# A change to a kernel

A Trainium2 kernel in Tile. Each change is traced through the code before it is run; then its result is given, and at the end why.

## The inputs

From the reference program:

~~~python
D_MODEL = 2048
BATCH = 1
SEQ = 128
DEPTH = 2
DEC_BATCH = 1
DEC_SEQ = 128
PAST_LEN = 128
GRID_W = 64
N_MIXERS = 2
N_HYENA = (DEPTH + 1) // 2
N_RET = DEPTH // 2
D_FF = 4 * D_MODEL
EPS = 1e-6
HYENA_ORDER = 2
FILTER_BANDS = 16
FILTER_EMB = 1 + 2 * FILTER_BANDS
FILTER_WIDTH = 64
DECAY_FAST_PCT = 0.3
DECAY_SLOW_PCT = 1.5
DECAY_TARGET = 1e-2
MIN_DECAY = math.log(DECAY_TARGET) / DECAY_SLOW_PCT
MAX_DECAY = math.log(DECAY_TARGET) / DECAY_FAST_PCT
RET_HEADS = 8
RET_DK = D_MODEL // RET_HEADS
RET_DV = 2 * D_MODEL // RET_HEADS
RET_CHUNK = 128
ROPE_BASE = 10000.0
kernel_name = "hyena_retnet_prefix_dit_step"
~~~

The reference program's inputs, by name, type and shape:

~~~text
x_prompt: float32 [1, 128, 2048]
x_sample: float32 [1, 128, 2048]
state_ret: float32 [1, 1, 2, 8, 256, 512]
c: float32 [1, 2048]
c_ctx: float32 [2048]
w_ada: float32 [2, 2048, 12288]
b_ada: float32 [2, 12288]
norm_g: float32 [2, 2, 2048]
final_g: float32 [2048]
hy_w_in: float32 [1, 2048, 6144]
hy_b_in: float32 [1, 6144]
hy_conv_w: float32 [1, 3, 6144]
hy_conv_b: float32 [1, 6144]
hy_f_w1: float32 [1, 33, 64]
hy_f_b1: float32 [1, 64]
hy_f_w2: float32 [1, 64, 64]
hy_f_b2: float32 [1, 64]
hy_f_w3: float32 [1, 64, 64]
hy_f_b3: float32 [1, 64]
hy_f_freq: float32 [1, 3, 64]
hy_f_wout: float32 [1, 64, 8192]
hy_f_skip: float32 [1, 2, 2048]
hy_w_out: float32 [1, 2048, 2048]
hy_b_out: float32 [1, 2048]
ret_w_qkvg: float32 [1, 2048, 12288]
ret_decay: float32 [1, 2, 8]
ret_gn_g: float32 [1, 4096]
ret_w_o: float32 [1, 4096, 2048]
mlp_w1: float32 [2, 2048, 8192]
mlp_w2: float32 [2, 8192, 2048]
~~~

## The kernel

This version passes the check below. Parts that the changes do not touch are left out, as marked.

~~~python
import math
from collections import deque
from contextlib import ExitStack
import numpy as np
import concourse.bass as bass
import concourse.tile as tile
from concourse import mybir
from concourse._compat import with_exitstack
F32 = mybir.dt.float32
F32R = mybir.dt.float32r
AF = mybir.ActivationFunctionType
ALU = mybir.AluOpType
PSUM = bass.MemoryType.PSUM
P = 128
D = 2048
KT = 16
EPS = 1e-6
# ... lines 18 to 27 stand in the diff
_n = 0
for _name, _cnt in (("b_in", 48), ("taps", 144), ("conv_b", 48), ("b_out", 16), ("norm_g", 64),
                    ("final_g", 16), ("gn_g", 32), ("b_ada", 192), ("c", 32), ("decay", 16), ("t", 1)):
    _COLS[_name] = (_n, _cnt)
    _n += _cnt
NCOL = _n
_HC = {"ident": 0, "ones": 128, "C": 256, "nS": 384, "C1": 512, "S": 640, "Ci": 768, "nSi": 896}
# ... lines 35 to 40 left out
    def tile(self, *a, **k):
        return self.pool.tile(*a, **k)
@with_exitstack
def hybrid_trunk_kernel(ctx: ExitStack, tc, a):
    nc = tc.nc
    V, S, T, G = nc.vector, nc.scalar, nc.tensor, nc.gpsimd
    ctx.enter_context(tc.manual_schedule())
    per = ctx.enter_context(tc.tile_pool(name="per", bufs=1))
    rawp = ctx.enter_context(tc.tile_pool(name="raw", bufs=NRAW))
    splp = ctx.enter_context(tc.tile_pool(name="spl", bufs=LOOK + 1))
# ... lines 51 to 58 stand in the diff
    xT = [per.tile([P, 2, 256], F32, name=f"xT{i}") for i in range(8)]
    def col(name, i, n=1):
        o = _COLS[name][0] + i
        return cols[:, o:o + n]
    def hcm(name):
        o = _HC[name]
        return hc[0][:, o:o + 128] if o < 256 else hc[1][:, o - 256:o - 128]
    def x_of(j):
        return xT[j // 2][:, j % 2, :]
# ... lines 68 to 77 left out
    modT = [per.tile([P, 6, KT, 2], F32, name=f"mod{l}") for l in range(2)]
    Amod = [per.tile([P, 2, KT, 2], F32, name=f"amod{l}") for l in range(2)]
    gbo = per.tile([P, KT, 2], F32, name="gbo")
    plan = []
    loads = []
    sums = deque()
    stream = {"dma": 0, "unit": 0, "live": 0, "look": LOOK}
    raws = {}
    uses = {}
    ready = deque()
    ada_state = {}
    halved = set()
    def key(u):
        if u[0] != "w":
            return u[1:5]
        return (u[1], u[2]) if u[1] in halved else u[1]
    def close_plan():
        seen = set()
        for u in plan:
# ... lines 97 to 100 left out
            if k not in seen:
                seen.add(k)
                if u[0] != "w":
                    src = a["w_ada"][k]
                else:
                    src = a[u[1][0]][u[1][1:]]
                    if u[1] in halved:
                        src = src[:, 1024 * u[2]:1024 * u[2] + 1024]
                loads.append((k, src))
    def dma_more():
        while stream["dma"] < len(loads) and stream["live"] < NRAW:
            k, src = loads[stream["dma"]]
            t = rawp.tile([P, 2048], F32, tag="raw", name="raw")
            nc.sync.dma_start(out=t[:, 0:src.shape[-1]], in_=src)
            raws[k] = t
            stream["dma"] += 1
            stream["live"] += 1
    def used(k):
        uses[k] -= 1
        if uses[k] == 0:
            del raws[k]
            stream["live"] -= 1
            dma_more()
    def ada_finish(l, v, half, ps):
        ks = slice(8 * half, 8 * half + 8)
        tr = nrm.tile([P, 8, 32], F32, tag="adatr", name="adatr")
        V.transpose(out=tr.rearrange("p k m -> p (k m)"), in_=ps)
# ... lines 128 to 142 left out
    def add_bias_out(j):
        x = x_of(j)
        for r in range(2):
            S.activation(out=x[:, r * 128:(r + 1) * 128], in_=x[:, r * 128:(r + 1) * 128], func=AF.Identity,
                         bias=gbo[:, j, r:r + 1], scale=1.0)
    def ada_state_of(u):
# ... lines 149 to 152 left out
        st_ = ada_state[k]
        st_["left"] -= 1
        return st_
    def ada_mm(st_, lhsT, rhs, last):
        if "ps" not in st_:
            st_["ps"] = pside.tile([P, 256], F32, tag="s", name="ada_ps")
# ... lines 159 to 179 left out
    def ada_pe(u):
        st_ = ada_state_of(u)
# ... lines 182 to 186 left out
    def ada_dve(u):
        st_ = ada_state_of(u)
        _, l, v, half, i, k, r = u
        w = raws[u[1:5]].rearrange("p (k c) -> p k c", k=2)
        kt = 2 * i + k
        if "acc" not in st_:
            while sums:
                sums.popleft()()
            st_["acc"] = adap.tile([P, 2, 1024], F32, tag="adaacc", name="adaacc")
        acc = st_["acc"][:, r]
        sc = cact[:, kt, r:r + 1]
# ... lines 198 to 204 left out
    def consume():
        if stream["unit"] >= len(plan):
            return False
        dma_more()
        if plan[stream["unit"]] is None:
            stream["unit"] += 1
            return True
        u = plan[stream["unit"]]
        stream["unit"] += 1
        if u[0] == "ap":
            ada_pe(u)
            return True
# ... lines 217 to 238 stand in the diff
            if callable(more):
                pending.append(more)
    def at(delay, f):
        clock["seq"] += 1
        side.append((clock["step"] + delay, clock["seq"], f))
        side.sort(key=lambda e: e[:2])
    def run_one():
        side.pop(0)[2]()
    def tick():
        clock["step"] += 1
        while side and side[0][0] <= clock["step"]:
# ... lines 250 to 253 left out
    def order(n, n_half, lead=LEAD):
        lead = min(lead, n) if n_half > 1 else 0
        return ([(t, h) for h in range(n_half) for t in range(lead)]
                + [(t, h) for t in range(lead, n) for h in range(n_half)])
    def products(acc, w, x, first, last):
        wh, wl = w
        T.matmul(acc, wh, x[:, 0:256], start=first, stop=False)
        T.matmul(acc, wh, x[:, 256:512], start=False, stop=False)
        T.matmul(acc, wl, x[:, 0:256], start=False, stop=last)
    def next_w():
# ... lines 264 to 272 stand in the diff
                accs[t] = pacc.tile([P, 256], F32, tag="acc", name="acc")
            elif t < FIRST // 2:
                bank = pacc.tile([P, 512], F32, tag="acc", name="acc2")
                clear(bank)
                accs[t], accs[t + FIRST // 2] = bank[:, 0:256], bank[:, 256:512]
                opens[t] = opens[t + FIRST // 2] = False
        def done(t):
            pending.append(lambda ev=evacs[t], acc=accs.pop(t): ev(acc))
        def step(t, hf):
# ... lines 282 to 294 stand in the diff
        def group(hf):
            ws_ = [(t, next_w()) for t in range(LEAD)]
            if hf == 0:
                for t, _ in ws_:
                    open_acc(t)
            for k in range(8):
                for t, (wh, wl) in ws_:
                    products(accs[t], (wh[:, k, :], wl[:, k, :]), act(hf * 8 + k), hf == 0 and k == 0,
                             hf == n_half - 1 and k == 7 and clear is None)
        if first is not None:
            for t, hf in todo[:FIRST]:
                first(t)
# ... lines 307 to 310 left out
            todo = todo[FIRST + LEAD:]
        elif mid is not None:
            todo = todo[LEAD:]
# ... lines 314 to 322 left out
            todo = todo[LEAD:]
        for t, hf in todo:
            step(t, hf)
    def gemm_v(act, ev):
        accs = [pacc.tile([P, 512], F32, tag="acc", name="accv") for _ in range(2)]
        for i in range(8):
            while not ready:
                consume()
            _, wh, wl = ready.popleft()
            wh, wl = (w.rearrange("p (k c) n -> p k (c n)", k=2) for w in (wh, wl))
            for k in range(2):
                x = act(2 * i + k)
                first, last = i == 0 and k == 0, i == 7 and k == 1
                for r in range(2):
                    hi, lo = (x[:, o + r * 128:o + (r + 1) * 128] for o in (0, 256))
# ... lines 338 to 345 left out
    def fill():
        if stream["unit"] < len(plan) and plan[stream["unit"]] is not None and plan[stream["unit"]][0] == "ap":
            consume()
    def top_up():
        while len(ready) < stream["look"] and consume():
            pass
    sq_acc = [None]
    def warm(func):
        t = nrm.tile([P, 1], F32, tag="warm", name="warm")
        S.activation(out=t, in_=eps, func=func)
    def residual(l, vec, j, acc, last):
        x = x_of(j)
        for r in range(2):
# ... lines 359 to 366 stand in the diff
            S.activation(out=sq_acc[0], in_=x_of(0), func=AF.Square)
            return
        sq = nrm.tile([P, 256], F32, tag="sq", name="sq")
        if j == 15:
            V.tensor_tensor(out=sq, in0=x_of(j), in1=x_of(j), op=ALU.mult)
        else:
            S.activation(out=sq, in_=x_of(j), func=AF.Square)
        if j < 15:
            V.tensor_tensor(out=sq_acc[0], in0=sq_acc[0], in1=sq, op=ALU.add)
        else:
            sq_acc.append(sq)
    def rstd_a():
        ps = pside.tile([P, 2], F32, tag="s", name="ms_ps")
# ... lines 380 to 385 left out
        S.activation(out=rt, in_=ps, func=AF.Sqrt, bias=eps)
# ... lines 387 to 398 left out
    def norm_mod(l, h, pool):
# ... lines 400 to 402 left out
        rstd = rstd_b(dg)
        for _ in range(FILL):
            fill()
        tiles = []
        norm_tiles(l, h, rstd, pool, NORM_SEQ[0], tiles)
        def mid():
# ... lines 409 to 461 stand in the diff
        return out + extra[j:] + main[len(main) - tail:]
    def ada(l, vs, n_pe, lead=0):
        out = []
        for half in range(2):
            for v in vs:
                for i in range(8):
                    if (i + 1) * n_pe // 8 > i * n_pe // 8 or (half == 0 and v == vs[0] and i < lead):
                        out.append(("ap", l, v, half, i))
                    else:
                        out += [("ad", l, v, half, i, k, r) for k in range(2) for r in range(2)]
                if n_pe < 8:
                    out += [None] * 4
        return out
    def mlp_plan(l):
        out = []
        for q in range(4):
            out += ws("w1", lambda t, h: (("w1", l, 16 * q + t), h), 16, 2)
            out += ws("w2", lambda t, h: (("w2", l, q, t), h), 16, 2)
        return out
    def wo_plan(g):
        return [("w", ("w_o", g, t // 2), t % 2) for t in range(16)]
    ret_plan = [[], []]
    for h in range(8):
        for lo, n in ((0, 4), (4, 4), (8, 4)):
            if lo == 4:
                ret_plan[h > 2] += [("w", ("w_qkvg", h, 4 + i // 2), i % 2) for i in range(8)]
            else:
                ret_plan[h > 2] += ws("w_qkvg", lambda t, hf: (("w_qkvg", h, lo + t), hf), n, 2)
# ... lines 490 to 498 stand in the diff
            plan += first[n:FIRST + LEAD]
            n = FIRST
        plan.append(u)
# ... lines 502 to 510 stand in the diff
        plan += main[:LEAD if n else 0] + extra[:n] + weave(main[LEAD if n else 0:], extra[n:], 8 if n else 0, tail)
    close_plan()
    lg = per.tile([P, 16], F32, name="lg")
    kdec = per.tile([P, 16], F32, name="kdec")
    def log_decays():
        e = [nrm.tile([P, 16], F32, name=f"lge{i}") for i in range(4)]
        dec = col("decay", 0, 16)
        S.activation(out=e[0], in_=dec, func=AF.Abs)
        S.activation(out=e[0], in_=e[0], func=AF.Exp, scale=-1.0)
        V.tensor_scalar(out=e[1], in0=e[0], scalar1=2.0, scalar2=None, op0=ALU.add)
        V.reciprocal(e[1], e[1])
        V.tensor_tensor(out=e[1], in0=e[1], in1=e[0], op=ALU.mult)
        V.tensor_tensor(out=e[2], in0=e[1], in1=e[1], op=ALU.mult)
# ... lines 524 to 527 left out
        V.tensor_tensor(out=e[3], in0=e[3], in1=e[1], op=ALU.mult)
        V.tensor_scalar(out=e[0], in0=dec, scalar1=0.0, scalar2=None, op0=ALU.min)
        V.scalar_tensor_tensor(out=lg, in0=e[3], scalar=-2.0, in1=e[0], op0=ALU.mult, op1=ALU.add)
        for d in range(2):
            S.activation(out=kdec[:, 8 * d:8 * d + 8], in_=lg[:, 8 * d:8 * d + 8], func=AF.Exp,
                         scale=kcol[:, d:d + 1])
    with ExitStack() as hy:
        up = hy.enter_context(tc.tile_pool(name="hy_u", bufs=8))
# ... lines 536 to 545 left out
        S.dma_start(out=h3[64:65, :], in_=a["fsmall"][0:1, 326:454])
        S.dma_start(out=hc[0], in_=a["hc"][:, 0:256])
# ... lines 548 to 560 left out
        S.activation(out=cact.rearrange("p k r -> p (k r)"), in_=col("c", 0, 32), func=AF.Silu)
# ... lines 562 to 570 left out
        V.tensor_tensor(out=fb[0:64], in0=freq, in1=fbias, op=ALU.mult)
        hcur = [featT]
        def sin_layer(i):
# ... lines 574 to 576 left out
            S.activation(out=arg[0:64], in_=ps[0:64, 0:128], func=AF.Identity, scale=freq[:, i:i + 1],
                         bias=fb[0:64, i:i + 1])
# ... lines 579 to 590 left out
            dst = h3 if i == 2 else fl.tile([P, 128], F32, tag=f"hf{i}", name="hf")
# ... lines 592 to 613 left out
        rs0 = {}
# ... lines 615 to 624 left out
        h0 = []
        es = ExitStack()
        nt = es.enter_context(tc.tile_pool(name="nt0", bufs=4))
# ... lines 628 to 636 left out
        for u in range(16):
# ... lines 638 to 640 left out
            consume()
            if u in (0, 2):
                sin_layer(1 + u // 2)
            if u >= 4 and u % 3 != 1:
                filters()
            if 5 <= u < 9:
                for j in range(4):
                    square(4 * (u - 5) + j)
            if u == 11:
# ... lines 650 to 658 stand in the diff
        def clear_bank(bank):
            T.matmul(bank, row1[0:1, P:], win[0:1, 0:512], start=True, stop=False)
        def ahead(t):
            if 0 < t < FIRST - 2:
                filters()
            if t == FIRST - 2:
                stream["look"] = 1
            if t == FIRST - 1:
                stream["look"] = 0
                end = 32 + FIRST + LEAD
                while stream["unit"] < end:
# ... lines 670 to 676 stand in the diff
            stream["look"] = LOOK
            warm(AF.Sqrt)
# ... lines 679 to 697 stand in the diff
                         bias=col("b_in", n), scale=1.0)
            dst = xbs[b][:, part, i]
            t0 = hs.tile([P, 2, 128], F32, tag="cv", name="cv", bufs=2)
            S.activation(out=t0, in_=pj[:, :, 1:129], func=AF.Identity, scale=col("taps", 48 + n),
                         bias=col("conv_b", n))
            V.scalar_tensor_tensor(out=t0, in0=pj[:, :, 0:128], scalar=col("taps", n), in1=t0,
                                   op0=ALU.mult, op1=ALU.add)
            V.scalar_tensor_tensor(out=dst, in0=pj[:, :, 2:130], scalar=col("taps", 96 + n), in1=t0,
                                   op0=ALU.mult, op1=ALU.add)
            if part == 0 and i == 1:
                hy_queue(b)
        def hy_queue(b):
            xb = xbs[b]
            st = {"src": xb[:, 0]}
            def tr():
                ps = pside.tile([P, 2, 2, 128], F32, tag="s", name="vt_ps")
# ... lines 714 to 727 stand in the diff
                V.tensor_tensor(out=m[1], in0=ub, in1=kb, op=ALU.mult)
                V.tensor_tensor(out=m[0], in0=m[0], in1=m[1], op=ALU.subtract)
                V.tensor_tensor(out=m[1], in0=ua, in1=kb, op=ALU.mult)
                V.tensor_tensor(out=m[2], in0=ub, in1=ka, op=ALU.mult)
                V.tensor_tensor(out=m[1], in0=m[1], in1=m[2], op=ALU.add)
                st["y"] = (m[0], m[1])
            def inv(o):
                ps = pside.tile([P, 2, 2, 128], F32, tag="s", name="y_ps")
                ya, yb = st["y"]
                for i in range(2):
                    for r in range(2):
                        T.matmul(ps[:, i, r, :], ya[:, r, 128 * i:128 * i + 128], hcm("Ci"), start=True, stop=False)
                        T.matmul(ps[:, i, r, :], yb[:, r, 128 * i:128 * i + 128], hcm("nSi"), start=False, stop=True)
                z = hs.tile([P, 2, 2, 128], F32, tag="z", name="z", bufs=1)
                V.tensor_tensor(out=z, in0=ps, in1=xb[:, 1 + o], op=ALU.mult)
                st["src"] = z
            def fin():
                z = up.tile([P, 2, 512], F32R, tag="u", name="zt")
                src = st["src"].rearrange("p i r t -> p i (r t)")
# ... lines 747 to 769 stand in the diff
            up = es.enter_context(tc.tile_pool(name=f"mlp_u{l}", bufs=9))
            act, mid = norm_mod(l, 1, up)
            ms = es.enter_context(tc.tile_pool(name=f"mlp_s{l}", bufs=2))
            ma = es.enter_context(tc.tile_pool(name=f"mlp_m{l}", bufs=1))
            mT = [ma.tile([P, 2, 256], F32, name=f"mT{i}") for i in range(8)]
            for q in range(4):
                us = {}
                def evac(j, acc):
# ... lines 778 to 780 left out
                    S.activation(out=r, in_=acc, func=AF.Relu)
                    u = ms.tile([P, 256], F32, tag="uu", name="uu")
                    S.activation(out=u, in_=r, func=AF.Square)
                    return split_to(us[j // 2][:, j % 2], u)
                def evac2(j, acc):
                    m = mT[j // 2][:, j % 2]
                    if q == 0:
                        S.copy(m, acc)
# ... lines 789 to 797 stand in the diff
                flush(True)
            drain_side()
    at(40, log_decays)
    mlp(0)
    with ExitStack() as es:
        up = es.enter_context(tc.tile_pool(name="ret_u", bufs=6))
        act, mid = norm_mod(1, 0, up)
        rs = es.enter_context(tc.tile_pool(name="ret_s", bufs=1))
        rc = rs.tile([P, NRK], F32, name="rc")
# ... lines 807 to 812 left out
        def decay_mask(h):
            dt_ = up.tile([P, 1024], F32, tag="u", name="dmt")
            t = [dt_[:, 128 * d:128 * d + 128] for d in range(2)]
            for d in range(2):
                S.activation(out=t[d], in_=rm[:, 128 * d:128 * d + 128], func=AF.Exp,
                             scale=lg[:, 8 * d + h:8 * d + h + 1])
# ... lines 819 to 822 left out
        hd = {}
        yts = {}
        qdec = {}
        def q_decays(h):
            qdec[h] = rs.tile([P, 2, 2, 128], F32, tag="qdec", name="qdec")
            for g in range(2):
                for d in range(2):
                    S.activation(out=qdec[h][:, g, d], in_=rcm("q0" if d == 0 else "q1"), func=AF.Exp,
                                 scale=lg[:, 8 * d + h + g:8 * d + h + g + 1])
        def load_state(h, d):
            t = rs.tile([P, 2, 512], F32, tag="st", name="st")
            nc.gpsimd.dma_start(out=t, in_=a["state"][h, :, d].rearrange("p (q v) -> p q v", q=2))
            hd[h]["state", d] = t
# ... lines 836 to 842 stand in the diff
                S.activation(out=qk[:, 0, j], in_=acc, func=AF.Copy, scale=0.0625)
            else:
# ... lines 845 to 866 stand in the diff
            qk = s["qk"]
            x0, x1 = qk[:, :, 0, 128:256], qk[:, :, 1, 128:256]
            c, sn = (rcm(n).unsqueeze(1).broadcast_to([P, 2, 128]) for n in ("cos", "sin"))
            m = [rs.tile([P, 2, 128], F32, tag=f"rt{i}", name="rt") for i in range(3)]
            V.tensor_tensor(out=m[0], in0=x0, in1=c, op=ALU.mult)
            V.tensor_tensor(out=m[1], in0=x1, in1=sn, op=ALU.mult)
            V.tensor_tensor(out=m[2], in0=x0, in1=sn, op=ALU.mult)
            V.tensor_tensor(out=x0, in0=m[0], in1=m[1], op=ALU.subtract)
            V.tensor_tensor(out=m[1], in0=x1, in1=c, op=ALU.mult)
            V.tensor_tensor(out=x1, in0=m[2], in1=m[1], op=ALU.add)
        def scores(h):
            s = hd[h]
            qk = s["qk"]
            ps = pside.tile([P, 256], F32, tag="s", name="s_ps")
            for r in range(2):
# ... lines 882 to 891 stand in the diff
            for d in range(2):
                V.tensor_tensor(out=qd[:, d], in0=s["qk"][:, 1, :, 128:256],
                                in1=qdec[h - h % 2][:, h % 2, d].unsqueeze(1).broadcast_to([P, 2, 128]), op=ALU.mult)
            s["qd"] = qd
        def ktr(h):
            s = hd[h]
# ... lines 898 to 919 stand in the diff
            for q in range(2):
                T.matmul(s["y", 1], s["qd"][:, d, q, :], s["state", d][:, q, :], start=False, stop=(d == 1 and q == 1))
            if d == 0:
                load_state(h, 1)
            else:
                ystats(h, 1)
        def ystats(h, r):
            s = hd[h]
            if r == 0:
                s["mv"] = rs.tile([P, 2, 2], F32, tag="mv", name="mv", bufs=2)
            bs = rs.tile([P, 6], F32, tag="bs", name="bs", bufs=2)
            V.bn_stats(out=bs, in_=s["y", r])
            V.bn_aggr(out=s["mv"][:, r], in_=bs)
        def ynorm(h):
            s = hd[h]
            mv = s["mv"]
            rv = rs.tile([P, 2], F32, tag="rv", name="rv", bufs=2)
            S.activation(out=rv, in_=mv[:, :, 1], func=AF.Sqrt, bias=eps)
# ... lines 938 to 944 stand in the diff
        def ytr(h, half):
            s = hd[h]
            ps = pside.tile([P, 2, 2, 128], F32, tag="s", name="yt_ps")
            for i in range(2):
                for r in range(2):
                    jv = 2 * half + i
                    T.transpose(ps[:, i, r, :], s["yn"][:, r, 128 * jv:128 * jv + 128], hcm("ident"))
            yt = hp.tile([P, 2, 512], F32R, tag="h", name="yt") if h == 7 else \
                up.tile([P, 2, 512], F32R, tag="u", name="yt")
            for i in range(2):
                jv = 2 * half + i
                o = rs.tile([P, 256], F32, tag=f"rt{i}", name="o")
                V.scalar_tensor_tensor(out=o, in0=ps[:, i].rearrange("p r t -> p (r t)"),
                                       scalar=col("gn_g", 4 * h + jv), in1=s["sg"][:, jv], op0=ALU.mult, op1=ALU.mult)
                S.copy(yt[:, i, 0:256], o)
                at(1, lambda yt=yt, i=i, o=o: V.tensor_tensor(
                    out=yt[:, i, 256:512], in0=o, in1=yt[:, i, 0:256].bitcast(F32), op=ALU.subtract))
            at(1, lambda: yts.update({2 * h + half: yt}))
# ... lines 963 to 979 left out
    with tc.tile_pool(name="fin", bufs=4) as fp:
# ... lines 981 to 985 left out
def _consts():
# ... lines 987 to 998 left out
    inv = (10000.0 ** (-np.arange(64, dtype=np.float32) / np.float32(64))).astype(f)
# ... lines 1000 to 1023 left out
def _pack(i):
# ... lines 1025 to 1053 left out
    w_o = d["ret_w_o"][0].reshape(4, 8, 128, 8, 2, 128).transpose(0, 3, 2, 4, 1, 5).reshape(4, 8, 128, 2048)
    st = d["state_ret"].reshape(2, 8, 128, 2, 512).transpose(1, 2, 0, 3, 4).reshape(8, 128, 2, 1024)
# ... lines 1056 to 1060 left out
        "hy_w_in": _tiles(d["hy_w_in"][0], 16)[0], "hy_w_out": _tiles(d["hy_w_out"][0], 16)[0],
# ... lines 1062 to 1081 left out
~~~

## The check

Each version is built for the chip and then run in the instruction-level simulator with its race detector on. The run must end, and the outputs must be finite and agree with the reference within bounds. A version can fail by a data race, a semaphore race, a deadlock, NaN or inf, wrong values, a read of memory that it has not written, or a refusal by the build. The simulator fills memory that was never written with NaN and refuses most reads of bytes that still belong to an earlier tile. Tile gives a tile its slot at its first write; tiles of one tag take their slots in the order in which the code first writes them, while other ready work may be reordered; a deadlock over slots is found when the kernel is built. The race detector takes semaphore waits and drains, with what follows from them, as order. Queue order serves between TensorE's matmuls and transposes, except in the row-tile case below; on another engine it does not order a compute instruction's write after an earlier compute instruction's read, whatever the distance. It also counts as data races, when nothing orders them, two engines on one PSUM bank and 32-partition quadrant, reads included; two matmuls from different row tiles of one tiling mode into one bank and quadrant; and two Pool instructions in which different Q7 cores both read or both write the same 16 partitions, the cores being counted from each operand's start partition. A wait on an engine's compute instruction covers its earlier compute instructions. Most reads of SBUF or PSUM bytes last written under another tensor's name are refused, padding included.

## Change 1, to the kernel above

~~~diff
--- before.py
+++ after.py
@@ -18,10 +18,29 @@
 LOOK = 3
 NRAW = 5
 LEAD = 3
-FILL = 3
-NORM_SEQ = ("a0 c a1 a2 s c a3 s c w a4 s c a5 s c".split(), "a6 s w w c a7 s c s c s w".split())
+OLEAD = 4
+SKIP = 4
+FILL = 6
+NACC = 4
+N_HY = 5
+N_RET = 1
+HY_AT = (2, 4, 7, 9, 11, 13)
+D_SC = 3
+D_KT = 4
+D_Q = 5
+D_N = 2
+D_Y = 4
+D_YI = 7
+D_YN = 10
+D_YT = 12
+N_R34 = 2
+TAIL_RET = 8
+TAIL_HY = 12
+NORM_SEQ = ("M0 M1 A0 C0 M2 A1 C1 S0 M3 A2 C2 S1 M4 A3 C3 S2 W M5 A4 C4 S3 w M6 A5 C5 S4",
+            "W M7 A6 C6 S5 w W A7 C7 S6 w S7 W w")
 FIRST = 6
-FIRST_AT = 21
+NPJ = 4
+FIRST_AT = 19
 LAST = 3
 PI_SAFE = 3.1415925
 _COLS = {}
@@ -51,8 +70,8 @@
     hp = ctx.enter_context(tc.tile_pool(name="hp", bufs=8))
     nrm = ctx.enter_context(tc.tile_pool(name="nrm", bufs=1))
     adap = ctx.enter_context(tc.tile_pool(name="adap", bufs=1))
-    pacc = ctx.enter_context(tc.tile_pool(name="pacc", bufs=3, space=PSUM))
-    pside = ctx.enter_context(tc.tile_pool(name="pside", bufs=5, space=PSUM))
+    pacc = ctx.enter_context(tc.tile_pool(name="pacc", bufs=NACC, space=PSUM))
+    pside = ctx.enter_context(tc.tile_pool(name="pside", bufs=8 - NACC, space=PSUM))
     cols = per.tile([P, NCOL], F32, name="cols")
     nc.sync.dma_start(out=cols, in_=a["cols"])
     hc = [per.tile([P, 256], F32, name="hc"), None]
@@ -217,22 +236,34 @@
         if u[0] == "ad":
             ada_dve(u)
             return True
+        split_next(u)()
+        return True
+    def split_high():
+        dma_more()
+        u = plan[stream["unit"]]
+        assert u[0] == "w"
+        stream["unit"] += 1
+        return split_next(u)
+    def split_next(u):
         o = 0 if u[1] in halved else 1024 * u[2]
         src = raws[key(u)][:, o:o + 1024]
         wh = splp.tile([P, 8, 128], F32R, tag="wh", name="wh")
         wl = splp.tile([P, 8, 128], F32R, tag="wl", name="wl")
         whf = wh.rearrange("p k c -> p (k c)")
         S.copy(whf, src)
-        V.tensor_tensor(out=wl.rearrange("p k c -> p (k c)"), in0=src, in1=whf.bitcast(F32), op=ALU.subtract)
-        ready.append((u, wh, wl))
-        used(key(u))
-        return True
+        def low():
+            V.tensor_tensor(out=wl.rearrange("p k c -> p (k c)"), in0=src, in1=whf.bitcast(F32), op=ALU.subtract)
+            ready.append((u, wh, wl))
+            used(key(u))
+        return low
     pending = deque()
-    made, high = deque(), deque()
+    slots, lows = {}, deque()
     side = []
     clock = {"step": 0, "seq": 0}
     def flush(every=False):
         n = len(pending)
+        if every:
+            pending.reverse()
         while pending and (n or every):
             n -= 1
             more = pending.popleft()()
@@ -264,9 +295,9 @@
         while not ready:
             consume()
         return ready.popleft()[1:]
-    def gemm(act, n_half, evacs, mid=None, first=None, clear=None):
+    def gemm(act, n_half, evacs, mid=None, first=None, clear=None, lead=LEAD):
         accs, opens = {}, {}
-        todo = order(len(evacs), n_half, FIRST if first else LEAD)
+        todo = order(len(evacs), n_half, FIRST if first else lead)
         def open_acc(t):
             opens.setdefault(t, True)
             if first is None or t >= FIRST:
@@ -282,13 +313,14 @@
             if hf == 0:
                 open_acc(t)
             wh, wl = next_w()
+            waits = clear is not None and t < FIRST // 2
             for k in range(8):
                 products(accs[t], (wh[:, k, :], wl[:, k, :]), act(hf * 8 + k),
-                         hf == 0 and k == 0 and opens[t], hf == n_half - 1 and k == 7)
+                         hf == 0 and k == 0 and opens[t], hf == n_half - 1 and k == 7 and not waits)
             top_up()
             flush()
-            if hf == n_half - 1:
-                if t - FIRST // 2 in accs:
+            if hf == n_half - 1 and not waits:
+                if clear is not None and t < FIRST:
                     done(t - FIRST // 2)
                 done(t)
             tick()
@@ -359,8 +391,7 @@
             V.scalar_tensor_tensor(out=x[:, r * 128:(r + 1) * 128], in0=acc[:, r * 128:(r + 1) * 128],
                                    scalar=modT[l][:, vec, j, r:r + 1], in1=x[:, r * 128:(r + 1) * 128],
                                    op0=ALU.mult, op1=ALU.add)
-        if last:
-            square(j)
+        return (lambda: square(j)) if last else None
     def square(j):
         if j == 0:
             sq_acc[0] = nrm.tile([P, 256], F32, tag="sqacc", name="sqacc")
@@ -409,53 +440,61 @@
             norm_tiles(l, h, rstd, pool, NORM_SEQ[1], tiles)
         return (lambda k: tiles[k // 2][:, k % 2, :]), mid
     def norm_tiles(l, h, rstd, nt, seq, tiles, small=False):
-        def stage_a(i):
-            t = h32 = nt.tile([P, 2, 256], F32, tag="nt", name="nt") if small else \
+        def scale(i):
+            t = nt.tile([P, 2, 256], F32, tag="nt", name="nt") if small else \
                 nt.tile([P, 2, 512], F32, tag="u", name="nt")[:, :, 0:256]
             V.tensor_tensor(out=t, in0=xT[i], in1=rstd.unsqueeze(1).broadcast_to([P, 2, 256]), op=ALU.mult)
-            for k in range(2):
-                kt = 2 * i + k
-                for r in range(2):
-                    sc, sh = Amod[l][:, h, kt, r:r + 1], modT[l][:, 3 * h, kt, r:r + 1]
-                    o, x = h32[:, k, r * 128:(r + 1) * 128], t[:, k, r * 128:(r + 1) * 128]
-                    if (k, r) != (1, 1):
-                        S.activation(out=o, in_=x, func=AF.Identity, scale=sc, bias=sh)
-                    else:
-                        V.tensor_scalar(out=o, in0=x, scalar1=sc, scalar2=sh, op0=ALU.mult, op1=ALU.add)
-            return h32
-        def stage_c(h32):
+            slots[i] = [t]
+            part(i, 1, 1)
+        def part(i, k, r):
+            kt = 2 * i + k
+            sc, sh = Amod[l][:, h, kt, r:r + 1], modT[l][:, 3 * h, kt, r:r + 1]
+            x = slots[i][0][:, k, r * 128:(r + 1) * 128]
+            if (k, r) != (1, 1):
+                S.activation(out=x, in_=x, func=AF.Identity, scale=sc, bias=sh)
+            else:
+                V.tensor_scalar(out=x, in0=x, scalar1=sc, scalar2=sh, op0=ALU.mult, op1=ALU.add)
+        def modulate(i):
+            for k, r in ((0, 0), (0, 1), (1, 0)):
+                part(i, k, r)
+        def high(i):
             ht = hp.tile([P, 2, 512], F32R, tag="h", name="ht")
-            S.copy(ht[:, :, 0:256], h32)
-            return h32, ht
-        def stage_s(h32, ht):
+            S.copy(ht[:, :, 0:256], slots[i][0])
+            slots[i].append(ht)
+        def low(i):
+            h32, ht = slots.pop(i)
             V.tensor_tensor(out=ht[:, :, 256:512], in0=h32, in1=ht[:, :, 0:256].bitcast(F32), op=ALU.subtract)
             tiles.append(ht)
-        for step in seq:
-            if step == "w":
-                consume()
-            elif step[0] == "a":
-                made.append(stage_a(int(step[1])))
-            elif step == "c":
-                high.append(stage_c(made.popleft()))
+        for step in seq.split():
+            if step == "W":
+                lows.append(split_high())
+            elif step == "w":
+                lows.popleft()()
             else:
-                stage_s(*high.popleft())
+                {"M": scale, "A": modulate, "C": high, "S": low}[step[0]](int(step[1]))
+    def three(ps, wh, wl, xh, xl, stop=True):
+        T.matmul(ps, wh, xh, start=True, stop=False)
+        T.matmul(ps, wh, xl, start=False, stop=False)
+        T.matmul(ps, wl, xh, start=False, stop=stop)
     def split_to(dst, src):
         S.copy(dst[:, 0:256], src)
         return lambda: V.tensor_tensor(out=dst[:, 256:512], in0=src, in1=dst[:, 0:256].bitcast(F32), op=ALU.subtract)
     hy_in = []
     for b in range(8):
-        hy_in += [part * 16 + 2 * b + i for part in range(3) for i in range(2)]
-    def ws(name, idx, n, n_half):
-        return [("w",) + idx(t, h) for t, h in order(n, n_half)]
+        hy_in += [(b, part, i) for part in ((1, 0, 2) if b == 1 else range(3)) for i in range(2)]
+    hy_tile = [part * 16 + 2 * b + i for b, part, i in hy_in]
+    def ws(name, idx, n, n_half, lead=LEAD):
+        return [("w",) + idx(t, h) for t, h in order(n, n_half, lead)]
     def full(name, *lead):
         return lambda t, h: ((name,) + lead + (t,), h)
     def weave(main, extra, head=0, tail=0):
         span, m = main[head:len(main) - tail], len(extra)
         out, j = main[:head], 0
-        n, i = sum(u[1][0] != "w_o" for u in span), 0
-        for u in span:
+        free = [u[1][0] != "w_o" and (u[1][0] != "hy_w_out" or u[1][1] >= SKIP) for u in span]
+        n, i = sum(free), 0
+        for u, f in zip(span, free):
             out.append(u)
-            i += u[1][0] != "w_o"
+            i += f
             while j < m and (j + 1) * n <= (i + 1) * m:
                 out.append(extra[j])
                 j += 1
@@ -490,9 +529,10 @@
         if h in (2, 4, 7):
             ret_plan[1] += wo_plan(h // 2 - 1)
     ret_plan[1] += wo_plan(3)
-    halved.update(("hy_w_in", hy_in[t]) for t in range(FIRST))
-    first = [("w", ("hy_w_in", hy_in[t]), h) for t, h in order(48, 2, FIRST)]
+    halved.update(("hy_w_in", hy_tile[t]) for t in range(FIRST))
+    first = [("w", ("hy_w_in", hy_tile[t]), h) for t, h in order(48, 2, FIRST)]
     start = ada(0, (0, 1), 8)
+    halved.update(("hy_w_out", t) for t in range(OLEAD))
     n = 0
     for i, u in enumerate(start):
         if i == len(start) - LAST:
@@ -502,9 +542,9 @@
         while n < min(FIRST, (i - FIRST_AT) // 2 + 2):
             plan.append(first[n])
             n += 1
-    plan += weave(first[FIRST + LEAD:] + ws("hy_w_out", full("hy_w_out"), 16, 2), ada(0, (2, 3, 4), 5), 8, 24)
+    plan += weave(first[FIRST + LEAD:] + ws("hy_w_out", full("hy_w_out"), 16, 2, OLEAD), ada(0, (2, 3, 4), N_HY), 8, TAIL_HY)
     for main, extra, tail in ((mlp_plan(0), ada(0, (5,), 0, FILL) + ada(1, (0, 1), 0), 16),
-                              (ret_plan[0], ada(1, (2,), 4, FILL), 8), (ret_plan[1], ada(1, (3, 4), 0), 16),
+                              (ret_plan[0], ada(1, (2,), N_RET, FILL), TAIL_RET), (ret_plan[1], ada(1, (3, 4), N_R34), 16),
                               (mlp_plan(1), ada(1, (5,), 0, FILL), 48)):
         n = FILL if main is not ret_plan[1] else 0
         halved.update(u[1] for u in main[:LEAD if n else 0])
@@ -650,9 +690,9 @@
                 rs0["d"] = rstd_a()
             if u == 13:
                 rstd0()
-        for st_ in ("a0", "a1 c", "a2 s c", "a3 s c", "s c s"):
-            norm_tiles(0, 0, rs0["r"], nt, st_.split(), h0, True)
-            if st_ not in ("a0", "s c s"):
+        for st_ in ("M0 A0", "M1 C0 A1", "M2 S0 C1 A2", "M3 S1 C2 A3", "S2 C3 S3"):
+            norm_tiles(0, 0, rs0["r"], nt, st_, h0, True)
+            if st_ not in ("M0 A0", "S2 C3 S3"):
                 consume()
                 filters()
         stream["look"] = 2
@@ -670,7 +710,7 @@
                     consume()
                     if end - LAST <= stream["unit"] < end - LAST + 3:
                         filters()
-                norm_tiles(0, 0, rs0["r"], nt, "a4 c a5 a6 s c a7 s c s c s".split(), h0, True)
+                norm_tiles(0, 0, rs0["r"], nt, "M4 M5 A4 C4 M6 A5 C5 S4 M7 A6 C6 S5 A7 C7 S6 S7", h0, True)
                 filters(17)
         def mid0():
             consume()
@@ -679,19 +719,24 @@
             es.close()
             fls.close()
             hs.pool = hy.enter_context(tc.tile_pool(name="hy_s", bufs=1))
+            for k in ("C", "nS"):
+                hi, lo = (hs.tile([P, 128], F32R, name=f"{k}{i}") for i in range(2))
+                S.copy(hi, hcm(k))
+                V.tensor_tensor(out=lo, in0=hcm(k), in1=hi.bitcast(F32), op=ALU.subtract)
+                dft.append((hi, lo))
             for i in range(NPJ):
                 t = hs.tile([P, 2, 130], F32, name=f"pj{i}")
                 G.memset(t[:, :, 0:1], 0.0)
                 G.memset(t[:, :, 129:130], 0.0)
                 pjs.append(t)
         hs = _Late()
-        NPJ = 6
+        dft = []
         pjs = []
         zt = {}
         xbs = {}
         def hy_evac(b, part, i, acc, idx):
             n = part * 16 + 2 * b + i
-            if part == 0 and i == 0:
+            if b not in xbs:
                 xbs[b] = hs.tile([P, 3, 2, 2, 128], F32, tag="xb", name="xb", bufs=2)
             pj = pjs[idx % NPJ]
             S.activation(out=pj[:, :, 1:129], in_=acc.rearrange("p (r t) -> p r t", r=2), func=AF.Identity,
@@ -714,14 +759,17 @@
                 for r in range(2):
                     for i in range(2):
                         T.transpose(ps[:, r, i, :], st["src"][:, i, r, :], hcm("ident"))
-                vt = hs.tile([P, 512], F32, tag="vt", name="vt", bufs=1)
-                S.copy(vt, ps.rearrange("p r i t -> p (r i t)"))
-                st["vt"] = vt
+                src = ps.rearrange("p r i t -> p (r i t)")
+                vh = hs.tile([P, 512], F32R, tag="vt", name="vh", bufs=1)
+                vl = hs.tile([P, 2, 256], F32R, tag="m2", name="vl").rearrange("p r c -> p (r c)")
+                S.copy(vh, src)
+                V.tensor_tensor(out=vl, in0=src, in1=vh.bitcast(F32), op=ALU.subtract)
+                st["v"] = vh, vl
             def fwd(o):
                 ua = pside.tile([P, 2, 256], F32, tag="s", name="ua")
                 ub = pside.tile([P, 2, 256], F32, tag="s", name="ub")
-                T.matmul(ua.rearrange("p r c -> p (r c)"), hcm("C"), st["vt"], start=True, stop=True)
-                T.matmul(ub.rearrange("p r c -> p (r c)"), hcm("nS"), st["vt"], start=True, stop=True)
+                for u, w in zip((ua, ub), dft):
+                    three(u.rearrange("p r c -> p (r c)"), *w, *st["v"])
                 ka, kb = (spec[b][:, o, s].unsqueeze(1).broadcast_to([P, 2, 256]) for s in range(2))
                 m = [hs.tile([P, 2, 256], F32, tag=f"m{q}", name="m") for q in range(3)]
                 V.tensor_tensor(out=m[0], in0=ua, in1=ka, op=ALU.mult)
@@ -747,23 +795,22 @@
                 S.copy(z[:, :, 0:256], src)
                 V.tensor_tensor(out=z[:, :, 256:512], in0=src, in1=z[:, :, 0:256].bitcast(F32), op=ALU.subtract)
                 zt[b] = z
-            for delay, f in ((2, tr), (3, lambda: fwd(0)), (6, lambda: inv(0)), (8, tr), (9, lambda: fwd(1)),
-                             (12, lambda: (inv(1), fin()))):
-                at(delay, f)
+            late = max(0, hy_end[0] - clock["step"] - HY_AT[0])
+            hy_end[0] = clock["step"] + late + HY_AT[-1]
+            for delay, f in zip(HY_AT, (tr, lambda: fwd(0), lambda: inv(0), tr, lambda: fwd(1), lambda: (inv(1), fin()))):
+                at(late + delay, f)
+        hy_end = [0]
         evs = []
-        for b in range(8):
-            for part in range(3):
-                for i in range(2):
-                    idx = len(evs)
-                    evs.append(lambda acc, b=b, part=part, i=i, idx=idx: hy_evac(b, part, i, acc, idx))
+        for idx, (b, part, i) in enumerate(hy_in):
+            evs.append(lambda acc, b=b, part=part, i=i, idx=idx: hy_evac(b, part, i, acc, idx))
         gemm(lambda k: h0[k // 2][:, k % 2, :], 2, evs, mid0, ahead, clear_bank)
         def out_evac(j, acc):
-            residual(0, 2, j, acc, True)
+            return residual(0, 2, j, acc, True)
         def zact(k):
             while k // 2 not in zt:
                 run_one()
             return zt[k // 2][:, k % 2, :]
-        gemm(zact, 2, [lambda acc, j=j: out_evac(j, acc) for j in range(16)])
+        gemm(zact, 2, [lambda acc, j=j: out_evac(j, acc) for j in range(16)], lead=OLEAD)
         flush(True)
     def mlp(l):
         with ExitStack() as es:
@@ -789,9 +836,12 @@
                     else:
                         V.tensor_tensor(out=m, in0=m, in1=acc, op=ALU.add)
                     if q == 3:
-                        residual(l, 5, j, m, True)
-                        if l == 1:
-                            S.activation(out=x_of(j), in_=x_of(j), func=AF.Copy, scale=col("final_g", j))
+                        sq = residual(l, 5, j, m, True)
+                        def norm_in():
+                            sq()
+                            if l == 1:
+                                S.activation(out=x_of(j), in_=x_of(j), func=AF.Copy, scale=col("final_g", j))
+                        return norm_in
                 gemm(act, 2, [lambda acc, j=j: evac(j, acc) for j in range(16)], mid)
                 mid = None
                 gemm(lambda k: us[k // 2][:, k % 2, :], 2, [lambda acc, j=j: evac2(j, acc) for j in range(16)])
@@ -836,7 +886,6 @@
         def qk_evac(h, j, acc):
             if j == 0:
                 hd[h] = {"qk": rs.tile([P, 2, 2, 256], F32, tag="qk", name="qk"),
-                         "vt": rs.tile([P, 2, 512], F32, tag="vt", name="vt"),
                          "sg": rs.tile([P, 4, 256], F32, tag="sg", name="sg")}
             qk = hd[h]["qk"]
             if j < 2:
@@ -845,22 +894,26 @@
                 S.copy(qk[:, 1, j - 2], acc)
             if j == 3:
                 rotary(hd[h])
-                at(2, lambda: scores(h))
-                at(3, lambda: ktr(h))
-                at(4, lambda: (q_decays(h) if h % 2 == 0 else None, q_scaled(h)))
+                at(D_SC, lambda: scores(h))
+                at(D_KT, lambda: ktr(h))
+                at(D_Q, lambda: (q_decays(h) if h % 2 == 0 else None, q_scaled(h)))
         def v_evac(h, accs):
+            s = hd[h]
+            s["vh"] = rs.tile([P, 2, 512], F32R, tag="vh", name="vh")
+            s["vl"] = rs.tile([P, 2, 512], F32R, tag="vl", name="vl")
             for r in range(2):
-                S.copy(hd[h]["vt"][:, r], accs[r])
+                S.copy(s["vh"][:, r], accs[r])
+                V.tensor_tensor(out=s["vl"][:, r], in0=accs[r], in1=s["vh"][:, r].bitcast(F32), op=ALU.subtract)
             load_state(h, 0)
-            at(2, lambda: newstate(h, 0))
-            at(3, lambda: yout(h, 0))
-            at(4, lambda: newstate(h, 1))
-            at(5, lambda: yout(h, 1))
-            at(6, lambda: yinter(h, 0))
-            at(8, lambda: yinter(h, 1))
-            at(10, lambda: ynorm(h))
-            at(12, lambda: ytr(h, 0))
-            at(14, lambda: ytr(h, 1))
+            at(D_N, lambda: newstate(h, 0))
+            at(D_Y, lambda: yout(h, 0))
+            at(D_N + 2, lambda: newstate(h, 1))
+            at(D_Y + 2, lambda: yout(h, 1))
+            at(D_YI, lambda: yinter(h, 0))
+            at(D_YI + 2, lambda: yinter(h, 1))
+            at(D_YN, lambda: ynorm(h))
+            at(D_YT, lambda: ytr(h, 0))
+            at(D_YT + 2, lambda: ytr(h, 1))
         def g_evac(h, j, acc):
             S.activation(out=hd[h]["sg"][:, j], in_=acc, func=AF.Silu)
         def rotary(s):
@@ -882,10 +935,13 @@
                 for q in range(2):
                     T.matmul(ps[:, r * 128:(r + 1) * 128], qk[:, 0, q, r * 128:(r + 1) * 128],
                              qk[:, 1, q, r * 128:(r + 1) * 128], start=(q == 0), stop=(q == 1))
-            sd = rs.tile([P, 2, 128], F32, tag="sd", name="sd")
+            sd = rs.tile([P, 2, 128], F32, tag="rt0", name="sd")
             V.tensor_tensor(out=sd, in0=ps.rearrange("p (r i) -> p r i", r=2),
                             in1=dm[:, h].unsqueeze(1).broadcast_to([P, 2, 128]), op=ALU.mult)
-            s["sd"] = sd
+            s["sdh"] = rs.tile([P, 2, 128], F32R, tag="sdh", name="sdh")
+            s["sdl"] = rs.tile([P, 2, 128], F32R, tag="sdl", name="sdl")
+            S.copy(s["sdh"], sd)
+            V.tensor_tensor(out=s["sdl"], in0=sd, in1=s["sdh"].bitcast(F32), op=ALU.subtract)
         def q_scaled(h):
             s = hd[h]
             qd = rs.tile([P, 2, 2, 128], F32, tag="qd", name="qd")
@@ -898,22 +954,26 @@
             ps = pside.tile([P, 256], F32, tag="s", name="kt_ps")
             for q in range(2):
                 T.transpose(ps[:, 128 * q:128 * q + 128], s["qk"][:, 0, q, 0:128], hcm("ident"))
-            kd = rs.tile([P, 2, 256], F32, tag="kd", name="kd")
+            s["kdh"] = rs.tile([P, 2, 256], F32R, tag="kdh", name="kdh")
+            s["kdl"] = rs.tile([P, 2, 256], F32R, tag="kdl", name="kdl")
             for d in range(2):
-                S.activation(out=kd[:, d], in_=ps, func=AF.Copy, scale=kdec[:, 8 * d + h:8 * d + h + 1])
-            s["kd"] = kd
+                kc = kdec[:, 8 * d + h:8 * d + h + 1]
+                S.activation(out=s["kdh"][:, d], in_=ps, func=AF.Copy, scale=kc)
+                V.scalar_tensor_tensor(out=s["kdl"][:, d], in0=ps, scalar=kc, in1=s["kdh"][:, d].bitcast(F32),
+                                       op0=ALU.mult, op1=ALU.subtract)
         def newstate(h, d):
             s = hd[h]
             for q in range(2):
                 ps = pside.tile([P, 512], F32, tag="s", name="ns_ps")
-                T.matmul(ps, s["kd"][:, d, 128 * q:128 * q + 128], s["vt"][:, 0, :], start=True, stop=True)
+                kh, kl = (s[n][:, d, 128 * q:128 * q + 128] for n in ("kdh", "kdl"))
+                three(ps, kh, kl, s["vh"][:, 0, :], s["vl"][:, 0, :])
                 so = rs.tile([P, 512], F32, tag="so", name="so", bufs=2)
                 S.copy(so, ps)
                 S.dma_start(out=a["new_state"][h, d, q], in_=so)
         def yout(h, r):
             s = hd[h]
             s["y", r] = pside.tile([P, 512], F32, tag="s", name="y_ps")
-            T.matmul(s["y", r], s["sd"][:, r, :], s["vt"][:, r, :], start=True, stop=(r == 0))
+            three(s["y", r], s["sdh"][:, r, :], s["sdl"][:, r, :], s["vh"][:, r, :], s["vl"][:, r, :], r == 0)
             ystats(h, r) if r == 0 else None
         def yinter(h, d):
             s = hd[h]
@@ -938,7 +998,7 @@
             V.reciprocal(rv, rv)
             mr = rs.tile([P, 2], F32, tag="mr", name="mr", bufs=2)
             V.scalar_tensor_tensor(out=mr, in0=mv[:, :, 0], scalar=-1.0, in1=rv, op0=ALU.mult, op1=ALU.mult)
-            s["yn"] = rs.tile([P, 2, 512], F32, tag="yn", name="yn")
+            s["yn"] = rs.tile([P, 2, 512], F32R, tag="vl", name="yn").bitcast(F32)
             for r in range(2):
                 S.activation(out=s["yn"][:, r], in_=s["y", r], func=AF.Identity, scale=rv[:, r:r + 1],
                              bias=mr[:, r:r + 1])
~~~

### Trace

1. The hunks in order.
 - Constants: `FILL` 3→6, `FIRST_AT` 21→19, `NPJ` 6→4; new delays, tails and `NORM_SEQ`.
 - PSUM: `pacc` 3→4 banks, `pside` 5→4, tags "acc" and "s".
 - `split_high`/`split_next`: tags "wh", "wl", "raw".
 - `flush(True)` reverses `pending`.
 - `gemm`: `lead`, `waits`, stop flags.
 - `residual` returns its square.
 - `norm_tiles`: in-place modulation through `slots`.
 - `three`, `hy_in` as triples, `hy_tile`, `weave` with `SKIP`, halved `hy_w_out`.
 - `mid0`: `dft`.
 - Hyena: `vh` on "vt", `vl` on "m2", `hy_end`.
 - `evac2` returns `norm_in`.
 - Retention: `vh`, `vl`, `sdh`, `sdl`, `kdh`, `kdl`; `sd` on "rt0", `yn` on "vl".

2. PSUM banks total 4+4 = 8, the whole of PSUM. Can `pacc` run out? In the first gemm, tiles 0..5 share three banks, (0,3), (1,4), (2,5). Step (3,1) queues tiles 0 and 3; step (4,1) evacuates them. Step (6,0) opens a fourth bank. In `hy_w_out` with `lead=OLEAD`, step (0,0) opens bank 0 while tile 47 is pending, and its flush evacuates 47. Steps 1 to 3 open the rest: four live. Step (4,0) comes after tile 0 was evacuated in (1,1). `gemm_v` needs two plus one pending. No shortage.

3. Does `waits` leave tiles 0..2 unfinished? Their group is left open (`clear is None` in `group`). At t=3..5, `if clear is not None and t < FIRST` calls `done(t - 3)` then `done(t)`, so both halves of each bank are released after the last matmul there. At t=6 only `done(6)` runs. Each accumulator is popped once.

4. `pside` with four banks. `fwd` holds `ua` and `ub`, plus possibly `ada_ps`: three. In retention, `y,0` lives from +4 to +10 and `y,1` from +6 to +10; with `ada_ps` that is three, and the two `newstate` tiles at +4 come before `y,1`, each freed by `S.copy(so, ps)`. `ytr` starts at +12, after `ynorm` read both y banks. The filter code's PSUM tiles are left out, so its count is not formed.

5. Is there one `ada_ps` at a time? For n of 1, 2 or 5, unit i=0 of a half is "ad" unless it is a lead one, and opening `acc` first runs all `sums`. The lead applies only to half 0 of the first vector. The finishing lines are left out; the printed order gives one at a time.

6. Hyena order: might `inv(0)` read part 1, or `inv(1)` part 2, before they are written? `hy_queue` fires at part 0, i=1. Count flushes from step (5,1) as 0; step (t,0) for t≥6 is 1+2(t-6). Block 0: tiles 1 and 4 are evacuated at 0, tiles 2 and 5 at 1; `inv(0)` comes at delay 7. Block 1 has order 1,0,2: tile 9 is evacuated at 9, `late = max(0, 13-9-2) = 2`, so its events run from 13 to 24; tile 11 is evacuated at 13. Block 7 is queued at 77, ends at 90; tile 47 is evacuated at 85. All come before their readers.

7. `xb` has `bufs=2`. Block 2's first write is the evacuation of tile 12 at 15; block 0 ends at 13. Block 3: 27 against 24. Block 4: 39 against 35. Block 5: 51 against 46. Block 6: 63 against 57. Block 7: 75 against 68. In code order the old slot is always finished first, so no cycle. Making `xbs[b]` on `if b not in xbs` also serves block 1, whose part 1 is first.

8. `vl` shares "m2" with `m[2]`, one slot. `tr` writes it, `fwd` reads it in `three`, and only then is `m[2]` written; the second `tr` follows at +9, after `fwd` at +4. Across blocks the chain from `hy_end` starts the next `tr` no earlier than the previous `fin`. `vh` on "vt" behaves alike.

9. `zact(14)` for step (0,1) of `hy_w_out` falls at 89 and needs `zt[7]`, due at 90. `while k // 2 not in zt: run_one()` runs the last event early; tile 47 was evacuated at 85, so its operand exists.

10. Operands. `three` multiplies F32R by F32R with up to 512 columns, one bank. The F32R pieces are written by Scalar or Vector in F32R. Each subtraction has one PSUM input (`ps`, `accs[r]`) and one SBUF input, respecting the Trainium skill's PSUM page: at most one tensor input from PSUM for VectorE. `kdl` is `ps*kc - kdh`, correct. `three` drops only low×low. In `y,1`, `three` leaves the group open and `yinter` adds with `start=False`, then stops; it is alone in its bank, so no other `first_mm` clears its bits.

11. Retention slots. `yn` takes "vl" at +10; `vl`'s last readers are `newstate(h,1)` at +4 and `yout(h,1)` at +6. The next `vl` comes after eight g steps and eight qk steps, past `ytr` at +14. "rt0": `o` is last read at +15; the next `rotary` follows the sixteen steps; `sd` is written three ticks after `rotary`. `sdh`, `kdh` and `qd` have later users only in the next head. The ticks of `gemm_v` are left out; `ktr` at +4 from the last qk evacuation should precede `newstate`, due two ticks after `v_evac`.

12. Split order. Does `assert u[0] == "w"` hold? At a norm, `ready` holds the three leading units, then six "ap" units (the `None` entries come after the i loop), taken by six `fill` calls. The next eight are "w", and the `NORM_SEQ` pair has one W and three. That matches the old four `w`. One W is outstanding at most, and four "wh" slots hold three ready plus one; the second sequence runs from `mid`, whose exact place is left out.

13. `norm_tiles` in place: M writes `t`, A rewrites it, C copies, S subtracts. Order per index holds in all strings, and at most three live in `nt0`'s four. S runs 0..7, so `tiles` is ordered.

14. `flush(True)` reversed: `pending` is [square 14, evac 15]. Reversed, evac 15 runs, appends square 15, and then squares 14 and 15 run in order, so `sq_acc` is complete for `rstd_a`. `norm_in` squares before the `final_g` scaling. The retention call of `residual` is in lines left out; whether it returns the closure is not visible.

15. Weights: `hy_tile` gives the same `part*16+2*b+i` as `hy_evac`. Halved `hy_w_out` keys are `("hy_w_out", t)`, and the plan and gemm both use `OLEAD`. Live raws stay within 5: three lead tiles plus one ada tile plus the next.

16. `mid0` reads `hcm("C")` from `hc[1]`; its load is left out. SBUF: `hy_s` gains four 512-byte tiles and loses two 1040-byte ones; `ret_s` gains 14 KiB and loses 11. The total cannot be formed.

17. No fault is established. The riskiest access is `xb` and "m2" reuse across blocks, closed by `late = max(0, hy_end[0] - clock["step"] - HY_AT[0])`. Remaining doubt lies in unseen lines: filter banks, the retention `residual` call, SBUF space. The forecast is a pass.

Verdict before the run: it passes the check (chance of passing: 77 in 100).

### Result

The version passed the check.

## Why change 1 passed

A near version deadlocked:

~~~text
DeadlockException: Deadlock detected!
Tile xb_1909 (needed by I-1914, InstTensorScalarPtr from kernel.py::747) is waiting for a slot of tag 'xb' (without tag= or offset=, a tile's tag is its name) of pool 'hy_s' (bufs=2); all of that tag's slots are held by xb_1350, xb_1434.
Tile raw_2015 (needed by I-2016, InstDMACopy from kernel.py::132) is waiting for a slot of tag 'raw' (without tag= or offset=, a tile's tag is its name) of pool 'raw' (bufs=5); all of that tag's slots are held by raw_1785, raw_1901, raw_1907, raw_1970, raw_2009.
If the tiles on a line above must be live at the same time, raise bufs= for their tag or give some of them another tag.
[cut]
~~~

From that version to this one:

~~~diff
--- before.py
+++ after.py
@@ -39,7 +39,8 @@
 NORM_SEQ = ("M0 M1 A0 C0 M2 A1 C1 S0 M3 A2 C2 S1 M4 A3 C3 S2 W M5 A4 C4 S3 w M6 A5 C5 S4",
             "W M7 A6 C6 S5 w W A7 C7 S6 w S7 W w")
-FIRST = 8
-FIRST_AT = 20
-LAST = 2
+FIRST = 6
+NPJ = 4
+FIRST_AT = 19
+LAST = 3
 PI_SAFE = 3.1415925
 _COLS = {}
@@ -715,11 +716,13 @@
             consume()
             stream["look"] = LOOK
-            for k, k1 in (("C", "C1"), ("nS", "S")):
-                S.copy(hcm(k1).bitcast(F32R), hcm(k))
-                V.tensor_tensor(out=hcm(k).bitcast(F32R), in0=hcm(k), in1=hcm(k1), op=ALU.subtract)
             warm(AF.Sqrt)
             es.close()
             fls.close()
             hs.pool = hy.enter_context(tc.tile_pool(name="hy_s", bufs=1))
+            for k in ("C", "nS"):
+                hi, lo = (hs.tile([P, 128], F32R, name=f"{k}{i}") for i in range(2))
+                S.copy(hi, hcm(k))
+                V.tensor_tensor(out=lo, in0=hcm(k), in1=hi.bitcast(F32), op=ALU.subtract)
+                dft.append((hi, lo))
             for i in range(NPJ):
                 t = hs.tile([P, 2, 130], F32, name=f"pj{i}")
@@ -728,5 +731,5 @@
                 pjs.append(t)
         hs = _Late()
-        NPJ = 6
+        dft = []
         pjs = []
         zt = {}
@@ -766,6 +769,6 @@
                 ua = pside.tile([P, 2, 256], F32, tag="s", name="ua")
                 ub = pside.tile([P, 2, 256], F32, tag="s", name="ub")
-                for u, hi, lo in ((ua, "C1", "C"), (ub, "S", "nS")):
-                    three(u.rearrange("p r c -> p (r c)"), hcm(hi).bitcast(F32R), hcm(lo).bitcast(F32R), *st["v"])
+                for u, w in zip((ua, ub), dft):
+                    three(u.rearrange("p r c -> p (r c)"), *w, *st["v"])
                 ka, kb = (spec[b][:, o, s].unsqueeze(1).broadcast_to([P, 2, 256]) for s in range(2))
                 m = [hs.tile([P, 2, 256], F32, tag=f"m{q}", name="m") for q in range(3)]
~~~

The easiest place to break is the two-slot tag `xb`: block 2's first write needs block 0's slot. Tile takes slots in code order, and `tc.manual_schedule()` makes each engine issue its instructions in the order written, so block 0's last reader, `inv(1)` in the event `(inv(1), fin())`, must be issued before it.

Count steps from the flush that evacuates tile 1 and calls `hy_queue(0)`. The last `HY_AT` delay is 13, so that event runs in the tick of step 12, and `flush()` precedes `tick()` in a step.

With `FIRST = 6`, tile 1 is evacuated in step (5,1). Tile 12, which opens block 2, is evacuated in (13,0), step 15: block 0 is finished. With the near version's `FIRST = 8`, tile 1 waits until (6,1), while tile 12 still goes in (13,0), now step 12. That flush comes just ahead of the tick holding block 0's last event, so the slot's release lies behind the instruction that needs it.

The message agrees: `xb_1909`, needed by the Vector instruction I-1914, waits while `xb_1350` and `xb_1434` (likely blocks 0 and 1) hold both slots. The `raw` line is likely a consequence. The slot rule comes from Tile and the message. The `late` line stands in both versions and gives block 0 zero either way; `FIRST = 6` supplies the margin.

On a chip. No chip run of this version is shown, and a pass in the simulator leaves that open.

The trace in hindsight. The forecast was right. Step 7 decided it: 15 against 13 for block 2, and 27/24, 39/35, 51/46, 63/57, 75/68 all recount.

Step 17 is false in part: `xb` reuse "closed by `late = max(0, hy_end[0] - clock["step"] - HY_AT[0])`". That line also stands in the deadlocked version and is 0 for block 0. For block 2's `xb` the margin comes from `FIRST = 6`; for "m2" the line does serve.

Two smaller statements are also false, without harm. Step 10 says "Each subtraction has one PSUM input", but the subtractions that make `lo` in `mid0` and `sdl` in `scores` read SBUF only, which still keeps the limit of one PSUM input. Step 14 says that `pending` is [square 14, evac 15]. After the two-half gemms of `hy_w_out` and the MLP it is [evac 15] alone, because the flush of step (15,1) has already run square 14; only a gemm with one step per tile leaves both.

The pass settles the doubts left open in steps 4, 5, 11, 12, 14 and 16: filter banks, `ada_finish` order, `gemm_v` ticks, the place of `mid`, the retention `residual` call, the load of `hc[1]` and SBUF space. Those steps rested partly on left-out lines.

To carry over. When a change moves deferred work or the size of a lead group, count, for each rotating tag, the step of the next tile's first write against the step that issues the old tile's last reader, including whether flush or tick comes first within a step.
